# A change to a kernel

A Trainium2 kernel in raw Bass. Each change is traced through the code before it is run; then its result is given, and at the end why.

## The inputs

From the reference program:

~~~python
D_MODEL = 1024
BATCH = 1
SEQ = 512
DEPTH = 2
HEAD_DIM = 64
D_FF = 2816
D_PLE = 256
ATTN_Q_HEADS = 8
ATTN_KV_HEADS = 2
ATTN_GROUP = ATTN_Q_HEADS // ATTN_KV_HEADS
WINDOW = 128
ROPE_THETA = 500000.0
ROPE_DIM = HEAD_DIM // 4
MLSTM_HEADS = 4
MLSTM_CHUNK = 64
MLSTM_CONV = 4
GATE_CAP = 15.0
RWKV_HEADS = 4
RWKV_W_RANK = 64
RWKV_A_RANK = 64
RWKV_G_RANK = 128
RWKV_GN_EPS = 64e-5
NORM_EPS = 1e-6
NEG_INF = -1e30
ATTN_W = ATTN_Q_HEADS * HEAD_DIM
KV_W = ATTN_KV_HEADS * HEAD_DIM
MLSTM_W = MLSTM_HEADS * HEAD_DIM
RWKV_W = RWKV_HEADS * HEAD_DIM
D_MIX = ATTN_W + MLSTM_W + RWKV_W
ATTN_COLS = ATTN_W + 2 * KV_W
MLSTM_COLS = 4 * MLSTM_W + 2 * MLSTM_HEADS
RWKV_COLS = 3 * RWKV_W + RWKV_W_RANK + RWKV_A_RANK + RWKV_G_RANK
D_IN = ATTN_COLS + MLSTM_COLS + RWKV_COLS
DEPTH_2 = 1
N_HEADS_A = 8
N_KV_A = 2
GQA_GROUP = N_HEADS_A // N_KV_A
N_HEADS_B = 8
WIDTH_A = N_HEADS_A * HEAD_DIM
WIDTH_B = N_HEADS_B * HEAD_DIM
KV_WIDTH_A = N_KV_A * HEAD_DIM
CONV_WIDTH = 3
def setup_inputs(seed=0):
    out = dict(first_inputs(seed))
    for name, value in second_inputs(seed + 1).items():
        if name != "x":
            out[name + "_2"] = value
    return out
def setup_inputs(seed=0):
    import zlib
    import numpy as np
    out = dict(_drawn_inputs(seed))
    spreads = {}
    factors = {'attn_sinks': 6.024,
     'mlstm_i_bias': 8.0,
     'rwkv_k_k': 7.556,
     'rwkv_ln_b': 5.182,
     'ln_ffn2_post': 2.792,
     'ln_ple_pre': 3.942,
     'qa_norm_g_2': 8.0,
     'ka_norm_g_2': 8.0,
     'qb_norm_g_2': 6.523,
     'kb_norm_g_2': 8.0,
     'outa_norm_g_2': 4.639,
     'outb_norm_g_2': 4.156,
     'norm2_g_2': 3.239,
     'conv_b_2': 8.0}
    for name, (base, spread) in spreads.items():
        noise = np.random.default_rng([zlib.crc32(name.encode()), seed]).standard_normal(out[name].shape)
        drawn = base * np.exp(spread * noise) if base else spread * noise
        out[name] = __import__('jax').numpy.asarray(drawn.astype(out[name].dtype))
    for name, factor in factors.items():
        out[name] = (out[name] * factor).astype(out[name].dtype)
    return out
~~~

## The kernel

This version passes the check below. Parts that the changes do not touch are left out, as marked.

~~~python
from contextlib import ExitStack
import numpy as np
import concourse.bass as bass
from concourse import mybir
F32 = mybir.dt.float32
I32 = mybir.dt.int32
F32R = mybir.dt.float32r
ACT = mybir.ActivationFunctionType
ALU = mybir.AluOpType
AX = mybir.AxisListType.X
P = 128
S = 512
D = 1024
# ... lines 14 to 18 left out
NT = S // P
# ... lines 20 to 23 left out
CHUNK = 64
# ... lines 25 to 30 left out
VEC = {}
_at = 0
for _name, _n in (("ffn1_pre", 8), ("ffn1_post", 8), ("mix_pre", 8), ("mix_post", 8), ("ffn2_pre", 8),
                  ("ffn2_post", 8), ("ple_pre", 8), ("ple_post", 8), ("conv", 16), ("m_norm", 2), ("mu", 8),
                  ("w0", 2), ("a0", 2), ("k_k", 2), ("k_a", 2), ("r_k", 2), ("ln_w", 2), ("ln_b", 2),
# ... lines 36 to 47 left out
class Stage:
# ... lines 49 to 54 left out
    def sb(self, name, shape, dt=F32):
        return self.ctx.enter_context(self.nc.sbuf_tensor(f"{self.name}_{name}", shape, dt))
# ... lines 57 to 59 left out
    def sem(self, name):
        s = self.sem_ctx.enter_context(self.nc.semaphore(f"{self.name}_{name}"))
        self.sems.append(s)
        return s
# ... lines 64 to 81 left out
class Chain:
    def __init__(self, eng, sem):
        self.eng, self.sem, self.n = eng, sem, 0
    def mark(self, ins):
        self.n += 1
        ins.then_inc(self.sem, 1)
# ... lines 88 to 90 left out
    def link(self, ins):
        self.mark(ins)
# ... lines 93 to 111 left out
        self.n, self.slot, self.after, self.src = n, slot, after, src
class Weights:
# ... lines 114 to 118 left out
    def add(self, src, slot):
# ... lines 120 to 149 left out
def products_up(nc, c, bank, n, a, b):
    W = c.W
    t = slice(a * P, b * P)
    for k in range(KD):
        cols = slice(k * P, (k + 1) * P)
        for i, (part, moving) in enumerate(((W.hi(n), c.h_hi), (W.hi(n), c.h_lo), (W.lo(n), c.h_hi))):
            m = nc.tensor.matmul(c.ps[:, bank, t], part[:, cols], moving[:, k, t], start=(k == 0 and i == 0),
                                 stop=(k == KD - 1 and i == 2))
    return m
def products_down(nc, c, bank, n, x_hi, x_lo, first, final, halves=(0, 1)):
# ... lines 160 to 167 left out
class Turn:
    def __init__(self, c, t, post, half=False, bank=lambda n: 2 * n):
        self.c, self.t, self.post, self.half, self.bank = c, t, post, half, bank
# ... lines 171 to 186 left out
    def scalar_post(self, act, nc, n, y):
# ... lines 188 to 190 left out
        nc.scalar.activation(c.roots[:, 0, n:n + 1], c.sums[:, 0, n:n + 1], ACT.Sqrt,
                             bias=c.eps[:, 2:3] if self.half else c.eps[:, 0:1],
                             scale=(4.0 if self.half else 1.0) / D).then_inc(c.post_rooted, 1)
    def scalar_pre(self, act, nc, n):
# ... lines 195 to 201 left out
        nc.scalar.activation(c.roots[:, 1, n:n + 1], c.sums[:, 1, n:n + 1], ACT.Sqrt, bias=c.eps[:, 0:1],
                             scale=1.0 / D).then_inc(c.pre_rooted, 1)
# ... lines 204 to 208 left out
    def vector_post(self, dve, nc, n, y):
# ... lines 210 to 218 left out
        nc.vector.scalar_tensor_tensor(out=c.x[:, n, :], in0=c.yg[:, :], scalar=c.inv[:, 0, n:n + 1], in1=c.x[:, n, :],
                                       op0=ALU.mult, op1=ALU.add).then_inc(c.x_ready, 1)
# ... lines 221 to 237 left out
class Up:
    def __init__(self, c, turn, srcs, slots, order, segments, before=None):
        self.c, self.turn, self.order, self.segments, self.before = c, turn, order, segments, before
        self.u0, self.tiles = len(c.W.units), len(srcs)
        for n, src in enumerate(srcs):
            c.W.add(src, slots[n] if n < EARLY else RING[n % 2])
# ... lines 244 to 268 left out
class Down:
    def __init__(self, c, srcs, slots):
        self.c, self.d0, self.rows = c, len(c.W.units), len(srcs)
        for n, src in enumerate(srcs):
            c.W.add(src, slots[n])
# ... lines 274 to 329 left out
class Start:
# ... lines 331 to 373 left out
    def scalar_tables(self, act, nc):
# ... lines 375 to 379 left out
        nc.scalar.activation(c.rope[:, 0, :], c.pos, ACT.Sin, bias=c.half_pi[:, 0:1], scale=-1.0).then_inc(c.sines, 1)
    def vector_tables(self, dve, nc):
# ... lines 382 to 387 left out
        ch = Chain(dve, c.table_chain)
        dve.wait_ge(c.positions_loaded, 32)
        ch.link(nc.vector.tensor_copy(c.pos, c.pos_i[:, :]))
        ch.link(nc.vector.tensor_scalar(c.ang, c.pos, c.freq[:, 0:1], None, ALU.mult))
        ch.link(nc.vector.tensor_scalar(c.turns, c.ang, 1.0 / TWO_PI, MAGIC, ALU.mult, ALU.add))
        ch.link(nc.vector.tensor_scalar(c.turns, c.turns, MAGIC, None, ALU.subtract))
        for part in (C1, C2, C3):
            ch.link(nc.vector.scalar_tensor_tensor(out=c.ang, in0=c.turns, scalar=-part, in1=c.ang, op0=ALU.mult,
                                                   op1=ALU.add))
# ... lines 397 to 502 left out
class MixProj(Proj):
# ... lines 504 to 539 left out
    def first_part(self, act, nc, n):
        c, bank = self.c, self.c.ps[:, self.bank(n), :]
        if n == GATE_T:
            return
        if R_T <= n < R_T + KD:
            act.wait_ge(self.own_set, 1)
            m = nc.scalar.activation(c.proj[:, n, :], bank, ACT.Copy, scale=self.own[:, n - R_T:n - R_T + 1])
        elif n >= MO_T:
            m = nc.scalar.activation(c.proj[:, MO_AT + n - MO_T, :], bank, ACT.Sigmoid)
        elif n >= MQ_T:
            m = nc.scalar.activation(c.proj[:, QK_AT + n - MQ_T, :], bank, ACT.Copy, scale=self.tap(0, n))
# ... lines 551 to 566 left out
    def scalar_gates(self, act, nc, n):
        c = self.c
        if n == GATE_T + 2:
            act.wait_ge(c.gates_set, self.gates_before + 2)
            nc.scalar.activation(c.soft[:, :, :], c.gates[:, :, :], ACT.Tanh, scale=1.0 / CAP).then_inc(self.gate_act, 1)
            act.wait_ge(self.gate_act, 1)
            nc.scalar.activation(c.soft[:, 1, :], c.soft[:, 1, :], ACT.Exp, scale=-CAP).then_inc(self.gate_act, 1)
            act.wait_ge(self.gate_act, 2)
            nc.scalar.activation(c.soft[:, 1, :], c.soft[:, 1, :], ACT.Ln, bias=1.0).then_inc(self.gate_act, 1)
# ... lines 576 to 580 left out
    def vector_gates(self, dve, nc, n):
        c = self.c
        low, u, run_max = c.gates[:, 0, :], c.gates[:, 1, :], c.soft[:, 1, :]
        if n == GATE_T:
            dve.wait_ge(c.W.done, self.u0 + n + 1)
            for g, name in ((0, "i_bias"), (1, "f_bias")):
                rows = slice(32 * g, 32 * g + 4)
                nc.vector.tensor_scalar(c.gates[:, g, :], c.ps[rows, self.bank(n), :], self.vec[rows, VEC[name]:VEC[name] + 1],
                                        None, ALU.add).then_inc(c.gates_set, 1)
        if n == GATE_T + 3:
            dve.wait_ge(self.gate_act, 3)
            nc.vector.tensor_tensor_scan(low, run_max, run_max, 0.0, ALU.add, ALU.max).then_inc(self.gate_rows, 1)
            dve.wait_ge(self.gate_rows, 1)
            nc.vector.scalar_tensor_tensor(out=u, in0=c.soft[:, 0, :], scalar=CAP, in1=low, op0=ALU.mult,
                                           op1=ALU.add).then_inc(self.gate_rows, 1)
# ... lines 596 to 600 left out
    def tokens_before(self, dve, nc, n):
        c, bank = self.c, self.c.ps[:, self.bank(n), :]
        if R_T <= n < R_T + KD:
            u = c.proj[:, n, :]
            dve.wait_ge(c.stored, self.s0 + n + 1)
            nc.vector.scalar_tensor_tensor(out=u[:, 1:S], in0=bank[:, 0:S - 1],
                                           scalar=self.vec[:, VEC["mu"] + n - R_T:VEC["mu"] + n - R_T + 1], in1=u[:, 1:S],
                                           op0=ALU.mult, op1=ALU.add).then_inc(self.mixed, 1)
        if MQ_T <= n < MO_T:
            u, i = c.proj[:, QK_AT + n - MQ_T, :], n - MQ_T
            dve.wait_ge(c.stored, self.stored_with(n))
            for back in range(1, 4):
                if back > 1:
                    dve.wait_ge(self.tapped, 2 * i + back - 1)
                m = nc.vector.scalar_tensor_tensor(out=u[:, back:S], in0=bank[:, 0:S - back], scalar=self.tap(back, n),
                                                   in1=u[:, back:S], op0=ALU.mult, op1=ALU.add)
                m.then_inc(self.tapped if back < 3 else self.convolved, 1)
    def vector_with(self, dve, nc, attention, factors):
        c, W = self.c, self.c.W
        W.lo_to(dve, nc, self.u0 + EARLY)
        for n in range(SLOTS, self.tiles):
            if n == SLOTS:
                dve.wait_ge(c.consts_loaded, 48)
                dve.wait_ge(W.done, self.u0 + SLOTS)
                nc.vector.tensor_scalar(self.own[:, :], self.vec[:, VEC["mu"]:VEC["mu"] + KD], -1.0, 1.0, ALU.mult,
                                        ALU.add).then_inc(self.own_set, 1)
# ... lines 627 to 672 left out
class Ple:
    def __init__(self, c, turn_in, turn, w_gate, w_proj, p_t):
        self.c, self.turn_in, self.turn = c, turn_in, turn
        self.g0 = len(c.W.units)
        for n, src in enumerate([w_gate[k] for k in range(KD)] + [w_proj[0], p_t, w_proj[1]]):
            c.W.add(src, PLE_SLOTS[(0, 1, 2, 3, 4, 5, 6, 7, 8, 9, 10)[n]])
# ... lines 679 to 771 left out
R_AT, K_AT, V_AT, WA_AT, G_AT = 0, 2, 4, 6, 7
# ... lines 773 to 777 left out
class WindowAttention:
    SCALE = DH ** -0.5
    FIRST_BANK, SCORE_BANK, VALUE_BANK, TURN_BANK = 2, 4, 6, 7
    def __init__(self, st, c, proj, l, window_masks):
        self.st, self.c, self.proj, self.window_masks = st, c, proj, window_masks
# ... lines 783 to 909 left out
    def exponents(self, act, nc, h):
# ... lines 911 to 914 left out
        nc.scalar.activation(self.sink_exp[:, h % 2, :, 0], self.neg_top[:, h % 2, :].bitcast(F32), ACT.Exp, scale=self.SCALE,
                             bias=self.vec[:, VEC["sinks"] + h:VEC["sinks"] + h + 1]).then_inc(self.sink_exps, 1)
        for b in range(2):
# ... lines 918 to 921 left out
            nc.scalar.activation(self.probs[:, 2 * b:2 * b + 2, :].rearrange("p j q -> p (j q)")[:, 0:w],
                                 c.ps[:, self.SCORE_BANK + b, 0:w], ACT.Exp, scale=self.SCALE).then_inc(self.exps, 1)
# ... lines 924 to 954 left out
    def rotate(self, dve, nc, i):
# ... lines 956 to 967 left out
        nc.vector.tensor_tensor(u, self.rotated[:, :], self.turned_sin[:, :], ALU.add).then_inc(self.roped, 1)
# ... lines 969 to 997 left out
    def normalise(self, dve, nc, h):
# ... lines 999 to 1002 left out
        nc.vector.tensor_tensor(self.share[:, h % 2, :, :], o[:, :, DH:DH + 1], self.sink_exp[:, h % 2, :, :],
                                ALU.add).then_inc(self.summed, 1)
# ... lines 1005 to 1038 left out
class RwkvFactors:
    BOUND_BANKS, SCORE_BANKS, VALUE_BANK = (2, 3), (4, 5), 6
    def __init__(self, st, c, proj, attention, l, loras, reset):
        self.st, self.c, self.proj, self.attention = st, c, proj, attention
# ... lines 1043 to 1058 left out
    def vcol(self, name, j):
        return self.vec[:, VEC[name] + j:VEC[name] + j + 1]
# ... lines 1061 to 1128 left out
    def scalar_after(self, act, nc, n):
# ... lines 1130 to 1142 left out
        if n == 13:
            for j in range(2):
                act.wait_ge(self.lora_done, j + 1)
                nc.scalar.activation(self.rate[:, j, :], c.ps[:, self.BOUND_BANKS[j], :], ACT.Sigmoid,
                                     bias=self.vcol("a0", j)).then_inc(self.lora_out, 1)
        if n == 15:
            for j in range(2):
                act.wait_ge(self.lora_done, 2 + j + 1)
                nc.scalar.activation(self.cum_prev[:, j, :], c.ps[:, self.BOUND_BANKS[j], :], ACT.Sigmoid,
                                     bias=self.vcol("w0", j)).then_inc(self.lora_out, 1)
        if n == 17:
            act.wait_ge(self.kk_spread, 2)
            for j in range(2):
                act.wait_ge(self.cum_ready, 2 * (j + 1))
                nc.scalar.activation(self.grow[:, j, :], self.cum[:, j, :], ACT.Exp, scale=DECAY).then_inc(self.decayed, 1)
                nc.scalar.activation(self.cum[:, j, :], self.cum[:, j, :], ACT.Exp, scale=-DECAY).then_inc(self.decayed, 1)
                nc.scalar.activation(self.cum_prev[:, j, :], self.cum_prev[:, j, :], ACT.Exp, scale=-DECAY).then_inc(self.decayed, 1)
    def vector_before(self, dve, nc, n):
        c, mix = self.c, self.mix
        if n == 4:
            self.ch = Chain(dve, self.chain_s)
        if n == 10:
            self.proj.wait_tile(dve, R_T + K_AT + 1)
            for j in range(2):
                nc.vector.tensor_scalar(self.kk[:, j, :], mix[:, K_AT + j, :], self.vcol("k_k", j), None, ALU.mult).then_inc(self.kk_raw, 1)
# ... lines 1168 to 1170 left out
    def vector_after(self, dve, nc, n):
        c, mix, ch = self.c, self.mix, self.ch
# ... lines 1173 to 1181 left out
        if n == 15:
            self.proj.wait_tile(dve, R_T + V_AT + 1)
            for j in range(2):
                dve.wait_ge(self.lora_out, j + 1)
                k = mix[:, K_AT + j, :]
                ch.link(nc.vector.tensor_scalar(self.sq[:, j, :], self.rate[:, j, :], 1.0, self.vcol("k_a", j), ALU.subtract,
                                                ALU.mult))
                ch.link(nc.vector.scalar_tensor_tensor(out=k, in0=self.sq[:, j, :], scalar=1.0, in1=k, op0=ALU.add, op1=ALU.mult))
                nc.vector.scalar_tensor_tensor(out=self.sq[:, j, :], in0=mix[:, R_AT + j, :], scalar=self.vcol("r_k", j),
                                               in1=k, op0=ALU.mult, op1=ALU.mult).then_inc(self.bonus_in, 1)
                dve.wait_ge(self.kk_unit, j + 1)
                ch.link(nc.vector.tensor_tensor(self.rate[:, j, :], self.rate[:, j, :], self.kk[:, j, :], ALU.mult))
        if n == 16:
            dve.wait_ge(self.up_loaded, 32)
            for j in range(2):
                dve.wait_ge(self.lora_out, 2 + j + 1)
                nc.vector.tensor_tensor_scan(self.cum[:, j, :], self.reset[:, :], self.cum_prev[:, j, :], 0.0, ALU.mult,
                                             ALU.add).then_inc(self.cum_ready, 1)
# ... lines 1200 to 1221 left out
def recurrence_stage(nc, c, l, selectors, loras, chunk_masks):
    with Stage(nc, c, f"rec{l}") as st:
# ... lines 1224 to 1226 left out
        f_r, f_k, gate = mix[:, R_AT:R_AT + 2, :], mix[:, K_AT:K_AT + 2, :], st.sb("gate", [P, 2, S])
# ... lines 1228 to 1244 left out
        var_root, normed, turned_back = st.sem("var_root"), st.sem("normed"), st.sem("turned_back")
        padded, chain_s = st.sem("padded"), st.sem("dve_chain")
        qk, o_gate = c.proj[:, QK_AT:QK_AT + 4, :], c.proj[:, MO_AT:MO_AT + 2, :]
        run_max, low, u = c.soft[:, 1, :], c.gates[:, 0, :], c.gates[:, 1, :]
        select, select_r = st.sb("select", [SPREAD_ROWS, M_HEADS, P]), st.sb("select_r", [SPREAD_ROWS, M_HEADS, P], F32R)
        run_parts = st.sb("run_parts", [SPREAD_ROWS, S], F32R)
        run_hi, run_lo = run_parts[0:M_HEADS, :], run_parts[32:32 + M_HEADS, :]
        u_col, floor_col = st.sb("u_col", [P, NT, M_HEADS]), st.sb("floor_col", [P, NT, M_HEADS])
        v_tok = st.sb("v_tok", [P, NT, M_HEADS, DH + 1])
        weight, weighted_s = st.sb("weight", [P, 2, S]), st.sb("weighted", [P, NT, S])
        den = st.sb("den", [P, NT, M_HEADS])
        hid, sq = st.sb("hid", [P, NT, M_HEADS, DH]), st.sb("sq", [P, NT, DH])
        m_squares, m_root, m_inv = (st.sb(n, [P, NT, M_HEADS]) for n in ("m_squares", "m_root", "m_inv"))
        v_turned, u_turned, low_turned, max_spread = st.sem("v_turned"), st.sem("u_turned"), st.sem("low_turned"), st.sem("max_spread")
        v_copied, u_copied, floored = st.sem("v_copied"), st.sem("u_copied"), st.sem("floored")
        s_done, below_ready, w_ready = st.sem("s_done"), st.sem("below_ready"), st.sem("w_ready")
        weighted, nd_done = st.sem("weighted_ready"), st.sem("nd_done")
# ... lines 1262 to 1268 stand in the diff
        heads = [(h, h // 2, half(h)) for h in range(R_HEADS)]
        SQ_BANK, T_BANK, Y_BANK, SCORE_BANK, MAX_BANK, SUM_BANK = 0, 1, 4, 5, 6, 7
        ROW_BANKS = (2, 3)
        out_bank = lambda t: Y_BANK if t < NT - 1 else T_BANK
        local_banks = (Y_BANK, T_BANK)
        N_LOW, N_UP, AK = range(3)
        RB, RK = range(2)
        quarter = lambda bank, i: c.ps[:, bank, i * 2 * P:(i + 1) * 2 * P]
        by_head = lambda ap: ap.rearrange("p (h n) -> p h n", h=R_HEADS)
        with nc.Block() as block:
            @block.sync
            def _(sp):
                sp.dma_start(g_up[:, :], loras[l, 1]).then_inc(loaded, 16)
                sp.dma_start(masks[:, :, :], chunk_masks).then_inc(loaded, 16)
# ... lines 1283 to 1290 left out
            def _(pe):
                def turn(t):
                    cols = slice(t * P, (t + 1) * P)
# ... lines 1294 to 1297 left out
                    for q, src in enumerate((f_a, f_b, f_k, None)):
                        for j in range(2):
                            at = (2 * (q % 2) + j) * P
                            m = nc.tensor.transpose(c.ps[:, ROW_BANKS[q // 2], at:at + P],
                                                    src[:, j, cols] if src is not None else mix[:, V_AT + j, cols],
                                                    c.mat["ident"])
                    m.then_inc(turned, 1)
                def corners(t, left, right, at):
                    for j in range(2):
                        for q in range(2):
                            for k in range(2):
                                cols, to = slice(t * P + k * CHUNK, t * P + (k + 1) * CHUNK), (2 * at + j) * CHUNK
                                m = nc.tensor.matmul(c.ps[half(k), ROW_BANKS[q], to:to + CHUNK], left[half(q), j, cols],
                                                     right[half(q), j, cols], start=True, stop=True)
# ... lines 1312 to 1380 left out
                def steps_of_state(t):
                    pe.wait_ge(masked, 2 * min(t + 2, NT))
                    cols = lambda h: slice(h * DH, (h + 1) * DH)
                    for j in range(2):
                        at = j * P
                        four = [(k, h, half(h)) for k in range(2) for h in (2 * j, 2 * j + 1)]
                        for k, h, rows in four:
                            nc.tensor.matmul(c.ps[rows, ROW_BANKS[k], at:at + DH], X[half(k), t % 2, h, 0, :],
                                             tok[half(k), t % 3, QB, cols(h)], start=True, stop=True)
                        for k, h, rows in four:
                            nc.tensor.matmul(c.ps[rows, ROW_BANKS[k], at + DH:at + P], tok[half(k), t % 3, QB, cols(h)],
                                             X[half(k), t % 2, h, 1, :], start=True, stop=False)
                        for k, h, rows in four:
                            m = nc.tensor.matmul(c.ps[rows, ROW_BANKS[k], at + DH:at + P], tok[half(k), t % 3, QK, cols(h)],
                                                 tok[half(k), t % 3, QV, cols(h)], start=False, stop=True)
                            if (j, h) == (1, 3):
                                m.then_inc(gh_done, 1)
                def next_state(n):
                    t = n // 2
# ... lines 1400 to 1407 stand in the diff
                                             state[rows, n, j, :], start=True, stop=True)
                    m.then_inc(state_done, 1)
                def outputs(t):
# ... lines 1411 to 1416 stand in the diff
                                             r_prime[:, t % 2, j, k * CHUNK:(k + 1) * CHUNK], wide[:, (2 * t + k) % 4, j, :],
                                             start=(j == 0), stop=False, skip_group_check=True)
                    for h, j, rows in heads:
                        o = lambda k: c.ps[half(k), out_bank(t), 2 * P + h * DH:2 * P + (h + 1) * DH]
                        for k in range(2):
                            nc.tensor.matmul(o(k), r_t[half(k), t % 2, RB, h, :], X[half(k), t % 2, h, 1, :], start=False,
                                             stop=False, skip_group_check=True)
                        for k in range(2):
                            m = nc.tensor.matmul(o(k), r_t[half(k), t % 2, RK, h, :], tok[half(k), t % 3, QV, h * DH:(h + 1) * DH],
                                                 start=False, stop=True, skip_group_check=True)
                    m.then_inc(y_done, 1)
                def turn_back(t):
                    pe.wait_ge(normed, t + 1)
                    pe.wait_ge(r_ready, min(t + 2, NT))
                    if t == NT - 1:
                        pe.wait_ge(shaped, 2 * t)
                    for j in range(2):
                        m = nc.tensor.transpose(c.ps[:, Y_BANK, (2 + j) * P:(3 + j) * P], y[:, 2 * j:2 * j + 2, :],
                                                c.mat["ident"])
                    m.then_inc(turned_back, 1)
# ... lines 1437 to 1495 left out
                for t in range(NT):
                    more, h = t + 1 < NT, t
                    square(t, 1)
                    if t:
                        local(t - 1)
                        steps_of_state(t - 1)
# ... lines 1502 to 1539 left out
                steps_of_state(NT - 1)
# ... lines 1541 to 1547 left out
            def _(act):
# ... lines 1549 to 1565 left out
                def steps_of_state(t):
                    for k in range(2):
                        act.wait_ge(gh_done, 2 * t + k + 1)
                        if t >= 2:
                            act.wait_ge(state_ready, 2 * (t - 1) + 1)
                        nc.scalar.copy(GH[:, t % 2, k].rearrange("p j n -> p (j n)"), quarter(ROW_BANKS[k], 0)).then_inc(gh_copied, 1)
                def widen(n):
                    if n == 1:
                        act.wait_ge(padded, 1)
                    if n >= 4:
                        act.wait_ge(y_done, (n - 4) // 2 + 1)
                    act.wait_ge(state_ready, n + 1)
                    for q in range(2):
                        m = nc.scalar.copy(wide[half(q), n % 4, :, half(q)], state[half(q), n, :, :])
                    m.then_inc(widened, 1)
                def squares(t):
                    act.wait_ge(centred, t + 1)
                    nc.scalar.activation(y_sq[:, :, :], y[:, :, :], ACT.Square).then_inc(y_squared, 1)
                def root(t):
# ... lines 1585 to 1590 stand in the diff
                    nc.scalar.activation(weight[:, i % 2, 0:S - s * P], weight[:, i % 2, 0:S - s * P], ACT.Exp,
                                         scale=-1.0).then_inc(w_ready, 1)
                def head_squares(h):
                    act.wait_ge(hid_ready, h + 1)
                    if h:
                        act.wait_ge(h_summed, h)
                    nc.scalar.activation(sq[:, :, :], hid[:, :, h, :], ACT.Square).then_inc(h_squared, 1)
                def head_roots(j):
                    act.wait_ge(h_summed, 2 * (j + 1))
                    nc.scalar.activation(m_root[:, :, 2 * j:2 * j + 2], m_squares[:, :, 2 * j:2 * j + 2], ACT.Sqrt, bias=c.eps[:, 0:1],
                                         scale=1.0 / DH).then_inc(h_rooted, 1)
                rows_of(0)
                act.wait_ge(run_cleared, 1)
                nc.scalar.copy(run_hi, run_max).then_inc(run_first, 1)
# ... lines 1605 to 1610 left out
                for j in range(2):
                    act.wait_ge(gate_done, j + 1)
                    nc.scalar.copy(gate[:, j, :], c.ps[:, j, :]).then_inc(gate_ready, 1)
                act.wait_ge(u_turned, 1)
                nc.scalar.copy(u_col[:, :, :], c.ps[:, MAX_BANK, 0:NT * M_HEADS]).then_inc(u_copied, 1)
                for t in range(NT):
                    h = t
                    powers(t, 1)
                    if t:
                        steps_of_state(t - 1)
                    powers(t, 2)
                    if t == 0:
                        act.wait_ge(low_turned, 1)
                        nc.scalar.activation(floor_col[:, :, :], c.ps[:, SUM_BANK, 0:NT * M_HEADS], ACT.Exp).then_inc(floored, 1)
                    if t + 1 < NT:
# ... lines 1626 to 1631 stand in the diff
                    if t:
                        widen(2 * t - 1)
                        head_squares(h - 1)
                    powers(t, 5)
                    weights(h, 3)
                    if t:
                        widen(2 * t)
# ... lines 1639 to 1654 stand in the diff
                def masks_of_a(t):
                    dve.wait_ge(pairs, 2 * t + 1)
                    for q in range(2):
                        m = nc.vector.tensor_tensor(pair_t[:, t % 2, :, q::2, :],
                                                    c.ps[:, ROW_BANKS[q], 0:3 * P].rearrange("p (o j n) -> p o j n", o=3, j=2),
                                                    masks[:, 0:3, :].unsqueeze(2).to_broadcast([P, 3, 2, CHUNK]), ALU.mult)
                        if q == 0:
                            ch.mark(m)
                        else:
                            m.then_inc(masked, 1)
                    dve.wait_ge(masked, 2 * t + 1)
                    ch.wait()
                    if t >= 2:
                        dve.wait_ge(x_done, t - 1)
                    nc.vector.tensor_tensor(T[:, t % 2], pair_t[:, t % 2, N_UP], masks[:, 3, :].unsqueeze(1).to_broadcast(
                        [P, R_HEADS, CHUNK]), ALU.add).then_inc(t_first, 1)
                def masks_of_r(t):
# ... lines 1672 to 1674 left out
                    for q in range(2):
# ... lines 1676 to 1678 left out
                        if q == 0:
                            ch.mark(m)
# ... lines 1681 to 1685 left out
                def inverse(t, i):
# ... lines 1687 to 1689 left out
                    nc.vector.tensor_tensor(T[:, t % 2], T[:, t % 2], by_head(quarter(T_BANK, 0)), ALU.add).then_inc(t_ready, 1)
                def local(t):
# ... lines 1692 to 1694 left out
                    for k in range(2):
                        cols, own = slice(t * P + k * CHUNK, t * P + (k + 1) * CHUNK), slice(k * CHUNK, (k + 1) * CHUNK)
                        m = nc.vector.tensor_tensor(
                            r_prime[:, t % 2, :, own], c.ps[:, local_banks[k], 0:2 * P].rearrange("p (j n) -> p j n", j=2)[:, :, own],
                            f_r[:, :, cols], ALU.add)
                        if k == 0:
                            ch.mark(m)
                    m.then_inc(r_ready, 1)
                def carry(n):
# ... lines 1704 to 1707 left out
                    ch.link(nc.vector.tensor_tensor(carried[:, :, :], state[:, n, :, :], GH[:, t % 2, k, :, DH:P], ALU.add))
                    for j in range(2):
                        ch.mark(nc.vector.tensor_scalar(carried[:, j, :], carried[:, j, :], decay[:, j, end - 1:end], None, ALU.mult))
                    ch.wait()
                def next_state(n):
                    end = (n + 1) * CHUNK
                    dve.wait_ge(state_done, n + 1)
                    for j in range(2):
                        m = nc.vector.scalar_tensor_tensor(
                            out=state[:, n + 1, j, :], in0=c.ps[:, out_bank(n // 2), (n % 2) * P + j * DH:(n % 2) * P + (j + 1) * DH],
                            scalar=decay[:, j, end - 1:end], in1=carried[:, j, :], op0=ALU.mult, op1=ALU.add)
                        if j == 0:
                            ch.mark(m)
                        else:
                            m.then_inc(state_ready, 1)
                def centre(t):
                    dve.wait_ge(y_done, t + 1)
                    if t:
                        dve.wait_ge(turned_back, t)
                    o = by_head(quarter(out_bank(t), 1))
                    ch.link(nc.vector.tensor_reduce(y_mean[:, :], o, AX, ALU.add))
                    nc.vector.scalar_tensor_tensor(out=y[:, :, :], in0=y_mean[:, :].unsqueeze(2).to_broadcast([P, R_HEADS, DH]),
                                                   scalar=-1.0 / DH, in1=o, op0=ALU.mult, op1=ALU.add).then_inc(centred, 1)
                def variance(t):
                    dve.wait_ge(y_squared, t + 1)
                    nc.vector.tensor_reduce(y_var[:, :], y_sq[:, :, :], AX, ALU.add).then_inc(var_summed, 1)
                def norm(t):
                    dve.wait_ge(var_root, t + 1)
                    ch.link(nc.vector.reciprocal(y_inv[:, :], y_var[:, :]))
                    nc.vector.tensor_tensor(y[:, :, :], y[:, :, :], y_inv[:, :].unsqueeze(2).to_broadcast([P, R_HEADS, DH]),
# ... lines 1738 to 1750 stand in the diff
                    dve.wait_ge(u_copied, 1)
                    if i >= 2:
                        dve.wait_ge(weighted, i - 1)
                    nc.vector.tensor_scalar(weight[:, i % 2, 0:S - s * P], c.ps[:, MAX_BANK, s * P:S], col, col,
                                            ALU.max, ALU.subtract).then_inc(below_ready, 1)
                def weigh(h, s):
                    i = NT * h + s
                    dve.wait_ge(w_ready, i + 1)
                    ch.link(nc.vector.tensor_tensor(weight[:, i % 2, 0:P], weight[:, i % 2, 0:P], c.mat["causal"], ALU.mult))
                    dve.wait_ge(s_done, i + 1)
                    if h:
                        dve.wait_ge(nd_done, h)
                    nc.vector.scalar_tensor_tensor(out=weighted_s[:, s, s * P:S], in0=c.ps[:, SCORE_BANK, 0:S - s * P],
                                                   scalar=DH ** -0.5, in1=weight[:, i % 2, 0:S - s * P], op0=ALU.mult,
                                                   op1=ALU.mult).then_inc(weighted, 1)
                def normalise(h):
# ... lines 1767 to 1770 left out
                    ch.link(nc.vector.tensor_scalar(d, o[:, :, DH:DH + 1], -1.0, None, ALU.mult))
                    ch.link(nc.vector.tensor_tensor(d, d, o[:, :, DH:DH + 1], ALU.max))
                    ch.link(nc.vector.tensor_tensor(d, d, floor_col[:, :, h:h + 1], ALU.max))
                    ch.link(nc.vector.reciprocal(d, d))
                    nc.vector.tensor_tensor(hid[:, :, h, :], o[:, :, 0:DH], d.to_broadcast([P, NT, DH]),
                                            ALU.mult).then_inc(hid_ready, 1)
                def sum_squares(h):
                    dve.wait_ge(h_squared, h + 1)
                    nc.vector.tensor_reduce(m_squares[:, :, h], sq[:, :, :], AX, ALU.add).then_inc(h_summed, 1)
                def head_norm(j):
                    pair_of = slice(2 * j, 2 * j + 2)
                    dve.wait_ge(h_rooted, j + 1)
                    ch.link(nc.vector.reciprocal(m_inv[:, :, pair_of], m_root[:, :, pair_of]))
# ... lines 1784 to 1786 left out
                def head_out(j):
                    dve.wait_ge(h_turned, j + 1)
                    ch.mark(nc.vector.scalar_tensor_tensor(
                        out=c.y[:, 4 + j, :], in0=c.ps[:, (MAX_BANK, SUM_BANK)[j], :], scalar=c.vec[:, VEC["m_norm"] + j:VEC["m_norm"] + j + 1],
                        in1=o_gate[:, j, :], op0=ALU.mult, op1=ALU.mult))
                ch.mark(nc.vector.memset(state[:, 0, :, :], 0.0))
                ch.wait()
                dve.sem_inc(state_ready, 1)
                dve.wait_ge(loaded, 48)
                dve.wait_ge(run_first, 2)
                nc.vector.tensor_tensor(run_lo, run_max, run_hi.bitcast(F32), ALU.subtract).then_inc(run_split, 1)
                masks_of_a(0)
                a_values(0)
                masks_of_r(0)
                for t in range(NT):
                    more, h = t + 1 < NT, t
                    if t:
                        local(t - 1)
                        carry(2 * t - 2)
                        if t >= 2:
                            norm(t - 2)
                        normalise(h - 1)
                    if t == NT - 1:
# ... lines 1810 to 1820 stand in the diff
                    exponent(h, 2)
                    weigh(h, 1)
                    inverse(t, 3)
                    if t:
                        next_state(2 * t - 1)
                    if more:
                        masks_of_a(t + 1)
                    exponent(h, 3)
                    weigh(h, 2)
                    if t:
                        sum_squares(h - 1)
                    inverse(t, 4)
                    if more:
                        a_values(t + 1)
                    if t:
                        centre(t - 1)
                    inverse(t, 5)
                    weigh(h, 3)
                    if more:
                        masks_of_r(t + 1)
                    if t:
                        variance(t - 1)
                    if not more:
                        head_out(0)
                local(NT - 1)
                carry(NCH - 2)
                next_state(NCH - 2)
                norm(NT - 2)
# ... lines 1849 to 1858 stand in the diff
A_Q, A_K, A_V, B_Q, B_K, B_V = 0, 4, 5, 6, 10, 14
SPAN = 2 * S - P
def operands_of(h):
    half = lambda i: slice(DH * (i % 2), DH * (i % 2) + DH)
    if h < HEADS:
        g = h // GROUP
        return A_Q + h // 2, half(h), A_K, half(g), g, g
    b = h - HEADS
    return B_Q + b // 2, half(h), B_K + b // 2, half(h), HEADS // GROUP + b, HEADS // GROUP + b
NORM_A = [(A_Q + t, "qa") for t in range(4)] + [(A_K, "ka")]
NORM_B = [tile for t in range(4) for tile in ((B_Q + t, "qb"), (B_K + t, "kb"))]
def widen_head_factors(nc, c, wide, i):
    return nc.scalar.copy(wide[:, i % 2, :, :, :], c.head_inv[:, i, :, :].unsqueeze(3).to_broadcast([P, NT, 2, DH]))
def spread_head_factors(nc, c, bank, wide, i):
# ... lines 1873 to 1875 left out
class HeadNorm:
    SUM_BANK, SPREAD_BANKS, VALUE_BANKS = 4, (2, 3), (5, 2, 3, 6, 7)
    TILES, NA = NORM_A + NORM_B, len(NORM_A)
    def __init__(self, st, c, proj):
# ... lines 1880 to 1884 left out
        self.inverted, self.widened, self.spread = st.sem("inverted"), st.sem("widened"), st.sem("spread")
# ... lines 1886 to 1912 left out
    def tensor_after(self, pe, nc, n):
# ... lines 1914 to 1921 left out
        if 8 <= n < 8 + self.NA:
            t = n - 8
            pe.wait_ge(self.widened, t + 1)
# ... lines 1925 to 1944 left out
    def roots(self, act, nc, first, last):
        act.wait_ge(self.summed, last)
        nc.scalar.activation(self.root[:, first:last, :, :], self.c.ps[:, self.SUM_BANK, first * 2 * NT:last * 2 * NT],
                             ACT.Sqrt, bias=self.c.eps[:, 0:1], scale=1.0 / DH).then_inc(self.rooted, 1)
# ... lines 1949 to 1953 left out
    def scalar_after(self, act, nc, n):
# ... lines 1955 to 1962 left out
        if 7 <= n < 7 + self.NA:
# ... lines 1964 to 1968 left out
            widen_head_factors(nc, c, self.wide, t).then_inc(self.widened, 1)
# ... lines 1970 to 2002 left out
    def rotate(self, dve, nc, t):
# ... lines 2004 to 2016 left out
        nc.vector.tensor_tensor(c.proj[:, t, :], self.rotated[:, t % 2, :], self.turned_sin[:, t % 2, :],
                                ALU.add).then_inc(self.roped, 1)
# ... lines 2019 to 2060 left out
def full_attention_stage(nc, c, biases, following):
    TOTAL = 2 * HEADS
    with Stage(nc, c, "attn2") as st:
        ident_r, ones_r = st.sb("ident_r", [P, P], F32R), st.sb("ones_r", [P, P], F32R)
        bias = st.sb("bias", [P, 2, SPAN])
# ... lines 2066 to 2079 left out
        widened, spread, b_normed = st.sem("widened"), st.sem("spread"), st.sem("b_normed")
# ... lines 2081 to 2093 left out
        with nc.Block() as block:
            @block.sync
            def _(sp):
                for b in range(HEADS):
                    if b >= 2:
                        sp.wait_ge(bias_ready, b - 1)
                    sp.dma_start(bias[:, b % 2, :], biases[b]).then_inc(loaded[b % 2], 16)
# ... lines 2101 to 2104 left out
            def _(pe):
# ... lines 2106 to 2156 left out
                for h in range(TOTAL):
                    if h < HEADS:
# ... lines 2159 to 2162 left out
                        pe.wait_ge(widened, h + 1)
# ... lines 2164 to 2175 left out
            def _(act):
                nc.scalar.copy(ident_r[:, :], c.mat["ident"]).then_inc(consts, 1)
                nc.scalar.copy(ones_r[:, :], c.mat["ones"]).then_inc(consts, 1)
                def widen(b):
                    if b >= 2:
                        act.wait_ge(spread, b - 1)
                    widen_head_factors(nc, c, wide, len(NORM_A) + b).then_inc(widened, 1)
# ... lines 2183 to 2199 left out
                for h in range(TOTAL):
# ... lines 2201 to 2205 left out
                    if 0 <= b < HEADS:
# ... lines 2207 to 2209 left out
                        nc.scalar.copy(bias_hi[:, b % 3, :], bias[:, b % 2, :]).then_inc(bias_hi_ready, 1)
                    for j in range(NT):
# ... lines 2212 to 2214 left out
                        nc.scalar.activation(probs[:, h % 2, j, :], c.ps[:, 2 + (NT * h + j) % 3, :], ACT.Exp,
                                             scale=DH ** -0.5).then_inc(exps, 1)
# ... lines 2217 to 2223 left out
            def _(dve):
# ... lines 2225 to 2261 left out
                for h in range(TOTAL):
# ... lines 2263 to 2281 left out
                    if 0 <= b < HEADS:
                        dve.wait_ge(bias_hi_ready, b + 1)
                        nc.vector.tensor_tensor(bias_lo[:, b % 3, :], bias[:, b % 2, :], bias_hi[:, b % 3, :].bitcast(F32),
# ... lines 2285 to 2288 left out
class SecondOut(MixOut):
# ... lines 2290 to 2303 left out
    def scaled_hi(self, act, nc, k):
        c = self.c
        nc.scalar.activation(self.hi(k), c.y[:, k, :], ACT.Copy,
                             scale=c.vec2[:, VEC2["outa"] + k:VEC2["outa"] + k + 1]).then_inc(c.y_split, 1)
# ... lines 2308 to 2351 left out
    def scalar(self, act, nc):
# ... lines 2353 to 2364 left out
        nc.scalar.activation(c.group_root[:, :], c.ps[:, 7, 0:2 * NT], ACT.Sqrt, bias=c.eps[:, 0:1],
                             scale=2.0 / D).then_inc(c.group_rooted, 1)
# ... lines 2367 to 2372 left out
    def vector(self, dve, nc):
# ... lines 2374 to 2380 left out
        for g in range(2):
            dve.wait_ge(c.squared, HT * (g + 1))
            v = c.squares[:, g * HT:(g + 1) * HT, :]
            nc.vector.tensor_tensor(v[:, 0:2, :], v[:, 0:2, :], v[:, 2:4, :], ALU.add).then_inc(c.folded, 1)
            dve.wait_ge(c.folded, 2 * g + 1)
            nc.vector.tensor_tensor(v[:, 0, :], v[:, 0, :], v[:, 1, :], ALU.add).then_inc(c.folded, 1)
# ... lines 2387 to 2391 left out
        for n in range(NT):
            self.wait_first(dve, n)
            nc.vector.scalar_tensor_tensor(out=c.x[:, n, :], in0=pair(c, 2 * n), scalar=c.group_inv[:, n:n + 1],
                                           in1=c.x[:, n, :], op0=ALU.mult, op1=ALU.add).then_inc(c.x_first, 1)
        c.W.lo_to(dve, nc, self.down.d0 + KD + EARLY - 1)
        for n in range(NT):
            self.wait_second(dve, n)
            dve.wait_ge(c.x_first, n + 1)
            nc.vector.scalar_tensor_tensor(out=c.x[:, n, :], in0=pair(c, 2 * n), scalar=c.group_inv[:, NT + n:NT + n + 1],
                                           in1=c.x[:, n, :], op0=ALU.mult, op1=ALU.add).then_inc(c.x_ready, 1)
# ... lines 2402 to 2405 left out
class ConvFfn(Ffn):
# ... lines 2407 to 2424 left out
    def scalar(self, act, nc):
# ... lines 2426 to 2431 left out
        for n in range(UP):
# ... lines 2433 to 2440 left out
            nc.scalar.activation(c.conv[:, n % 4, :], c.ps[:, self.bank(n), :], ACT.Identity, bias=self.tap(n, 3),
                                 scale=self.tap(n, 1)).then_inc(c.middle, 1)
# ... lines 2443 to 2450 left out
    def vector(self, dve, nc):
        c, W = self.c, self.c.W
        def side_taps(n):
            d, u = c.conv[:, n % 4, :], c.ps[:, self.bank(n), :]
            dve.wait_ge(c.middle, n + 1)
            nc.vector.scalar_tensor_tensor(out=d[:, 1:S], in0=u[:, 0:S - 1], scalar=self.tap(n, 0), in1=d[:, 1:S],
                                           op0=ALU.mult, op1=ALU.add).then_inc(c.side, 1)
            dve.wait_ge(c.side, n + 1)
            nc.vector.scalar_tensor_tensor(out=d[:, 0:S - 1], in0=u[:, 1:S], scalar=self.tap(n, 2), in1=d[:, 0:S - 1],
                                           op0=ALU.mult, op1=ALU.add).then_inc(c.conv_ready, 1)
        def multiply(q):
            gate, value = c.conv[:, 2 * q % 4, :], c.conv[:, (2 * q + 1) % 4, :]
            dve.wait_ge(c.gelu_ready, q + 1)
            dve.wait_ge(c.conv_ready, 2 * q + 2)
            nc.vector.tensor_tensor(gate, gate, value, ALU.mult).then_inc(c.product, 1)
# ... lines 2466 to 2482 left out
        for n in range(NT):
            for half in range(2):
# ... lines 2485 to 2489 left out
                cols = slice(half * S, (half + 1) * S)
                nc.vector.tensor_tensor(c.x[:, n, cols], c.x[:, n, cols], c.ps[:, i, :], ALU.add).then_inc(c.result, 1)
    def store(self, sp, out):
        c = self.c
        for n in range(NT):
            for half in range(2):
                cols = slice(half * S, (half + 1) * S)
                sp.wait_ge(c.result, 2 * n + half + 1)
                sp.dma_start(out[n, :, cols], c.x[:, n, cols]).then_inc(c.out_stored, 16)
# ... lines 2499 to 2658 left out
def place(nc, c, ctx):
    def sb(name, shape, dt=F32):
        return ctx.enter_context(nc.sbuf_tensor(name, shape, dt))
    c.ps = ctx.enter_context(nc.psum_tensor("ps", [P, 8, S], F32))
# ... lines 2663 to 2675 left out
    def at(name, shape, offset, dt=F32):
        return nc.alloc_sbuf_tensor_at(name, shape, dt, offset=base + offset)
# ... lines 2678 to 2696 left out
    def sem(name):
        s = ctx.enter_context(nc.semaphore(f"dense_{name}"))
        held.append(s)
        return s
# ... lines 2701 to 2717 left out
        sem, held = signals(nc, c, ctx)
# ... lines 2719 to 2753 left out
def columns(w):
    k, n = w.shape
# ... lines 2756 to 2758 left out
def gate_up(w):
    t = columns(w)
    n = t.shape[0] // 2
# ... lines 2762 to 2772 left out
def layouts(inputs):
# ... lines 2774 to 2790 left out
    for l in range(DEPTH):
        def put(name, cols):
            vecs[l, :cols.shape[0], VEC[name]:VEC[name] + cols.shape[1]] = cols
# ... lines 2794 to 2800 left out
        for n in ("mu", "w0", "a0", "k_k", "k_a", "ln_w", "ln_b"):
# ... lines 2802 to 2838 left out
    for name, n in (("norm1", "norm1_g_2"), ("outa", "outa_norm_g_2"), ("outb", "outb_norm_g_2"), ("norm2", "norm2_g_2")):
        cols = per_partition(f[n])
        v2[:, VEC2[name]:VEC2[name] + cols.shape[1]] = cols
# ... lines 2842 to 2856 left out
def kernel(**inputs):
# ... lines 2858 to 2861 left out
    aps = {n[3:]: nc.dram_tensor(n, v.shape, mybir.dt.from_np(v.dtype), kind="ExternalInput").ap()
# ... lines 2863 to 2868 left out
~~~

## The check

Each version is built for the chip and then run in the instruction-level simulator with its race detector on. The run must end, and the outputs must be finite and agree with the reference within bounds. A version can fail by a data race, a semaphore race, a deadlock, NaN or inf, wrong values, a read of memory that it has not written, or a refusal by the build. The simulator fills memory that was never written with NaN and refuses most reads of bytes that still belong to an earlier tile.

## Change 1, to the kernel above

~~~diff
--- before.py
+++ after.py
@@ -1262,7 +1262,7 @@
         hid_ready, h_squared, h_summed = st.sem("hid_ready"), st.sem("h_squared"), st.sem("h_summed")
         h_rooted = st.sem("h_rooted")
         h_normed, h_turned = st.sem("h_normed"), st.sem("h_turned")
-        shaped, widened = st.sem("shaped"), st.sem("widened")
+        shaped, finished, widened = st.sem("shaped"), st.sem("finished"), st.sem("widened")
         run_cleared, run_first, run_split = st.sem("run_cleared"), st.sem("run_first"), st.sem("run_split")
         half = lambda i: slice(DH * (i % 2), DH * (i % 2) + DH)
         vcol = lambda name, j: c.vec[:, VEC[name] + j:VEC[name] + j + 1]
@@ -1400,8 +1400,6 @@
                     pe.wait_ge(gh_copied, n + 1)
                     pe.wait_ge(state_ready, n + 1)
                     pe.wait_ge(r_ready, t + 1)
-                    if 1 <= t < NT - 1:
-                        pe.wait_ge(shaped, 2 * t)
                     for h, j, rows in heads:
                         at = (n % 2) * P + j * DH
                         m = nc.tensor.matmul(c.ps[rows, out_bank(t), at:at + DH], GH[rows, t % 2, n % 2, j, 0:DH],
@@ -1411,6 +1409,8 @@
                     pe.wait_ge(r_ready, t + 1)
                     pe.wait_ge(state_ready, min(2 * t + 3, NCH))
                     pe.wait_ge(widened, 2 * t + 1)
+                    if 1 <= t < NT - 1:
+                        pe.wait_ge(shaped, 2 * t)
                     for j in range(2):
                         for k in range(2):
                             nc.tensor.matmul(c.ps[half(k), out_bank(t), (2 + j) * P:(3 + j) * P],
@@ -1585,6 +1585,13 @@
                     act.wait_ge(var_summed, t + 1)
                     nc.scalar.activation(y_var[:, :], y_var[:, :], ACT.Sqrt, bias=c.eps[:, 1:2],
                                          scale=1.0 / DH).then_inc(var_root, 1)
+                def shape(t):
+                    act.wait_ge(turned_back, t + 1)
+                    if t:
+                        act.wait_ge(finished, t)
+                    for j in range(2):
+                        nc.scalar.activation(out[:, j, :], c.ps[:, Y_BANK, (2 + j) * P:(3 + j) * P], ACT.Identity,
+                                             bias=vcol("ln_b", j), scale=vcol("ln_w", j)).then_inc(shaped, 1)
                 def weights(h, s):
                     i = NT * h + s
                     act.wait_ge(below_ready, i + 1)
@@ -1626,6 +1633,8 @@
                         rows_of(t + 1)
                     weights(h, 0)
                     powers(t, 3)
+                    if t >= 2:
+                        shape(t - 2)
                     weights(h, 1)
                     powers(t, 4)
                     weights(h, 2)
@@ -1639,16 +1648,19 @@
                     if t:
                         squares(t - 1)
                     solution(t)
+                    if t == NT - 1:
+                        steps_of_state(t)
                     if t:
                         root(t - 1)
                     if t == 2:
                         head_roots(0)
-                steps_of_state(NT - 1)
                 widen(NCH - 1)
+                shape(NT - 2)
                 head_squares(M_HEADS - 1)
                 squares(NT - 1)
                 head_roots(1)
                 root(NT - 1)
+                shape(NT - 1)
             @block.vector
             def _(dve):
                 ch = Chain(dve, chain_s)
@@ -1738,13 +1750,9 @@
                                             ALU.mult).then_inc(normed, 1)
                 def finish(t):
                     cols = slice(t * P, (t + 1) * P)
-                    dve.wait_ge(turned_back, t + 1)
-                    for j in range(2):
-                        nc.vector.tensor_scalar(out[:, j, :], c.ps[:, Y_BANK, (2 + j) * P:(3 + j) * P], vcol("ln_w", j),
-                                                vcol("ln_b", j), ALU.mult, ALU.add).then_inc(shaped, 1)
                     dve.wait_ge(shaped, 2 * (t + 1))
                     ch.link(nc.vector.tensor_tensor(out[:, :, :], out[:, :, :], bonus[:, :, cols], ALU.add))
-                    ch.mark(nc.vector.tensor_tensor(c.y[:, 6:8, cols], out[:, :, :], gate[:, :, cols], ALU.mult))
+                    nc.vector.tensor_tensor(c.y[:, 6:8, cols], out[:, :, :], gate[:, :, cols], ALU.mult).then_inc(finished, 1)
                 def exponent(h, s):
                     i, col = NT * h + s, u_col[:, s, h:h + 1]
                     dve.wait_ge(max_spread, h + 1)
@@ -1810,11 +1818,11 @@
                         head_norm(0)
                     exponent(h, 0)
                     inverse(t, 1)
-                    if t >= 2:
-                        finish(t - 2)
                     exponent(h, 1)
                     weigh(h, 0)
                     inverse(t, 2)
+                    if t >= 2:
+                        finish(t - 2)
                     if t:
                         next_state(2 * t - 2)
                         carry(2 * t - 1)
@@ -1849,10 +1857,10 @@
                 normalise(M_HEADS - 1)
                 centre(NT - 1)
                 sum_squares(M_HEADS - 1)
-                finish(NT - 2)
                 variance(NT - 1)
                 head_norm(1)
                 norm(NT - 1)
+                finish(NT - 2)
                 head_out(1)
                 finish(NT - 1)
 SECOND_TILES = 18
~~~

### Trace

1. The hunks, in the diff's order.
 - 1262: adds the semaphore `finished`.
 - 1400: removes `pe.wait_ge(shaped, 2 * t)` from PE `next_state` (t = 1, 2).
 - 1411: puts the same wait into PE `outputs`.
 - 1585: adds ACT `shape(t)`, which reads `c.ps[:, Y_BANK, 256:512]` (bank 4), writes `out`, and increments `shaped`.
 - 1626: calls `shape(t - 2)` after `powers(t, 3)`.
 - 1639 and 1648: moves ACT `steps_of_state(3)` into the last trip before `root(2)`, and adds `shape(2)` and `shape(3)` to the tail.
 - 1738: DVE `finish` loses the PSUM read and its `turned_back` wait, and ends with `finished`.
 - 1810 and 1849: DVE `finish(t-2)` moves behind `inverse(t, 2)`; tail `finish(2)` moves behind `norm(3)`.

2. Operands of `shape`. The old form was in × ln_w + ln_b on DVE. The new one is ACT `Identity` with `scale=vcol("ln_w", j)` and `bias=vcol("ln_b", j)`, which is func(scale·in + bias), the same value. The Trainium skill allows [128,1] pointer scale and bias and a PSUM read on ScalarE. `ConvFfn.scalar` already uses `ACT.Identity` with both columns. `vcol` is the same view as before. The shapes are [P,128] on both sides.

3. Counts of `shaped`. Each `shape` adds 2, so `finish(t)` at 2(t+1) sees 2, 4, 6, 8. `outputs(1)` wants 2, `outputs(2)` wants 4, and `turn_back(3)` wants 6. ACT is now the only incrementer and its queue is FIFO.

4. Reuse of `out`. Could `shape(1)` overwrite `out` while `finish(0)` reads it? `act.wait_ge(finished, t)` wants 1, which the last reader in `finish(0)` gives. `shape(2)` wants 2 and `shape(3)` wants 3. The `bonus` add is a `ch.link` before the gate product. `finish(t)` reads only after both halves have been counted.

5. Data under the moved wait. `next_state` writes bank 4 columns `(n % 2) * P + j * DH`, that is 0:256. `shape` reads 256:512. `start=True` clears written-bits over the bank, not data, so the transposed values survive. The next writer of 256:512 after `shape(0)` and `shape(1)` is `outputs`, which now carries the wait.

6. Banks under the moved wait. The skill says PE writing and ACT reading one bank × quadrant collide even at disjoint columns. Can PE `next_state(2)` overlap ACT `shape(0)`? The passing version had `next_state(2)` wait for `shaped` 2, which needed `turned_back` 1. PE order is unchanged there, so `turn_back(0)` is ahead of `next_state(2)` on PE. The remaining waits of `next_state(2)` are `gh_copied` 3, `state_ready` 3 and `r_ready` 2, and none of them covers `shape(0)`. The forward direction is therefore open.

7. The other direction: does `shape(0)` follow `next_state(2)`? On ACT it stands behind `powers(2, 3)`, which would wait for a PE product such as `square(2, 3)`. If PE issues that after `next_state(2)`, matmuls complete in program order and the read follows the write. If PE issues it earlier, nothing orders them. The bodies of `powers` and the PE order between `steps_of_state(t - 1)` and the end of the trip are left out, so this stays undecided. The same applies to `next_state(4)` against `shape(1)`. There is no `next_state` conflict for t = 3, since `out_bank(3)` is bank 1.

8. `next_state(3)` on PE needs `state_ready` 4, from DVE `next_state(2)`. On DVE that now follows `finish(0)`, hence `shaped` 2. So PE `next_state(3)` and the DVE reads of bank 4 columns 0:256 both come after `shape(0)`. The new place of `finish` keeps an ACT read and a DVE read of bank 4 apart. Earlier, `turn_back(0)` waits `r_ready` 2, so DVE's `local(1)` read is over before `shape(0)` can start.

9. Cycle in the loop, trip t = 2. DVE runs `norm(0)`, `normalise(1)`, `exponent(2,0)`, `inverse(2,1)`, `exponent(2,1)`, `weigh(2,0)`, `inverse(2,2)`, `finish(0)`. ACT needs `weights(2,0)` and `powers(2,3)` before `shape(0)`. `weigh(2,0)` wants `w_ready` from `weights(2,0)`, ahead of `shape`. `turn_back(0)` wants `normed` 1 and `r_ready` 2, both given earlier on DVE. The old `finish(0)` stood before `exponent(2,1)` and already needed `turn_back(0)`, so that transpose cannot depend on the later weights. One case remains: PE `next_state(3)` ahead of the product that `powers(2,3)` reads would close a cycle, but that order is left out. If `next_state(2)` stands ahead of that product, leaving the wait in it would itself have closed a cycle, so the move fits such an order, which step 7 needs.

10. Moved `steps_of_state(3)` on ACT. It waits `gh_done` 7 and 8 and `state_ready` 5. Could PE need `root(2)` first? `root(2)` feeds `norm(2)`, which on DVE follows `next_state(6)`. That needs PE `next_state(6)`, which needs `gh_copied` 7 from this very copy. PE's `turn_back(2)` must therefore come after its own `steps_of_state(3)`. `solution(3)` still precedes the copy. GH slot 1 was last used by states 2 and 3, and `state_ready` 5 covers them.

11. Tail. `widen(7)` wants `state_ready` 8 (one initial and seven steps) and `y_done` 2. `outputs(3)` wants `widened` 7, given before ACT blocks in `shape(2)`. `shape(2)` wants `turned_back` 3, fed by `norm(2)`, which DVE does before `normalise(3)`. ACT then does `head_squares(3)`, `squares(3)`, `head_roots(1)` and `root(3)`. DVE's `centre(3)`, `sum_squares(3)`, `variance(3)`, `head_norm(1)` and `norm(3)` meet these in the same order. `turn_back(3)` wants `shaped` 6 and `normed` 4. `finish(2)` gives `finished` 3 before `head_out(1)`, so `shape(3)` can start and then `finish(3)`. No cycle is visible.

12. Removed `turned_back` wait in `finish`: `shaped` follows `turned_back` on ACT, so it is implied. The last `c.y` write was a bare `ch.mark` before and is now `finished`. `head_out(1)` likewise ends without a later wait, and the block's end is left out. The semaphore total cannot be formed from the printed lines.

13. Weighing. Every data hazard on `out` and on bank 4 columns 256:512 closes by a printed wait. The riskiest access is `shape(t-2)` reading bank 4 against PE `next_state(2t-2)`. Its only cover is the stand behind `powers(t, 3)`, whose PE side is left out. The placing of `finish` before DVE `next_state`, and the wait move that a `next_state` ahead of the third square would require, favour an ordered schedule. The forecast is a pass, with an unordered PSUM bank access as the main alternative.

Verdict before the run: it passes the check (chance of passing: 62 in 100).

### Result

The version failed with a data race.

~~~text
PsumBankConflict: PSUM bank conflict (core 0): Activation READ(ps) and the earlier PE WRITE(ps) both use PSUM bank 4, partitions 0-31, and nothing orders them: the earlier instruction is PE instruction #3277 and engine Activation is only synchronized with PE instructions through #3266.
Prior Instruction I-5371 :  PE Matmult out=[dt.float32@ps_set+2112:[[4096, 64], [1, 64]]] in=[dt.float32@rec0_state_set+320:[[1152, 64], [1, 64]], dt.float32@rec0_gh_set+640:[[1024, 64], [1, 64]]] start_tensor_calc=True stop_tensor_calc=True tile_size=(64, 64) tile_position=(0, 0) 
Current Instruction I-5968 : ACT Activation wait:S[rec0_turned_back]>=1 out=[dt.float32@rec0_out_set:[[256, 128], [1, 128]]] in=[dt.float32@ps_set+2304:[[4096, 128], [1, 128]], dt.float32@vecs_set+102:[[228, 128], [1, 1]], dt.float32@vecs_set+100:[[228, 128], [1, 1]], 0] func=ActivationFunctionType.Identity  update:S[rec0_shaped]++1
~~~

## Trying a fix

Steps 6 and 7 left this pair open: #3277 writes bank 4 from column 64 with state 2, so it is `next_state(2)`; I-5968 is `shape(0)`, ordered behind PE only through #3266. `shape(t)` needs `state_done` 2t+3; step 8 closes the other side. `shape(1)` needs it too.

~~~diff
--- before.py
+++ after.py
@@ -1587,4 +1587,6 @@
                                          scale=1.0 / DH).then_inc(var_root, 1)
                 def shape(t):
+                    if t < NT - 2:
+                        act.wait_ge(state_done, 2 * t + 3)
                     act.wait_ge(turned_back, t + 1)
                     if t:
~~~

Counts 3 and 5 put `shape(0)` and `shape(1)` after `next_state(2)` and `next_state(4)`; `finish` keeps the following state products behind them. The run had executed #3277 before `shape(0)`, so the first wait closes no cycle. For the last trip that rests on a likely similar PE order. `shape(2)` and `shape(3)` get no new wait, since states 6 and 7 write bank 1. A fault hidden in the reordered tail is the main remaining risk. Chance of passing: 84 in 100.

The patched version passed the check.

The run confirms that the wait on `state_done` removes the reported race and closes no cycle in the simulator; it was not run on a chip. The patch cures the fault and keeps the change, but gives up starting `shape(0)` and `shape(1)` before `next_state(2)` and `next_state(4)` end. The forecast's "states 6 and 7" is off: the printed DVE steps end at `next_state(6)`. Its view of the last trip's PE order guessed at left-out lines.

## Why change 1 failed

The rule is from the Trainium skill (PSUM): a TensorE write and a ScalarE read of one bank and quadrant collide even at disjoint columns. On a chip an overlap of the two raises a hardware error and the read mostly returns wrong data. Before the change, `pe.wait_ge(shaped, 2 * t)` in `next_state` protected these lines. In `outputs` it guards only a writer of the columns that are read.

The trace in hindsight. Step 6 found the pair and the missing order: "none of them covers `shape(0)`". Step 7 left the other direction "undecided", resting on an assumed PE product behind `powers(2, 3)` that might follow `next_state(2)`. Step 13 then let the place of `finish` and the move of the wait "favour an ordered schedule". Step 9's remark that the move "fits such an order" read a reason into the edit. The message refutes that order.

The printed code pointed the other way. The removed wait was the only printed line holding `next_state(2)` behind the read of bank 4 columns 256:512. The new wait in `shape`, on `turned_back`, reaches PE only as far as a transpose that step 6 itself places ahead of `next_state(2)`. Step 5's data argument is right but does not bear on a bank conflict.

Step 8 holds, and the patched version leans on it: `next_state(3)` still comes after `shape(0)`. Step 9's possible cycle, which it left open, did not occur in the patched version, which keeps `shape` in the loop. The pair `next_state(4)` and `shape(1)` in step 7 likely had the same fault; it was not run without the new wait.

Step 12's remark that `head_out(1)` ends without a later wait overlooks the `ch.link` in `finish(3)`, which follows it on DVE and likely waits for its mark too; that has no part in the failure.

To carry over. When a PSUM wait moves from one matmul group to a later one, check every matmul between the old and new place that writes the same bank and quadrant, at any columns, against the reader the wait guarded. If no chain of waits and queue order, in either direction, orders that pair, it is a race. Where such a chain could only run through lines left out, the pair stays open, and the placing of the edit is no evidence for an order.
